# A change to a kernel

A Trainium2 kernel in Tile. Each change is traced through the code before it is run; then its result is given, and at the end why.

## The inputs

From the reference program:

~~~python
D_MODEL = 1024
BATCH = 1
SEQ = 512
DEPTH = 2
N_MIXERS = 2
HEAD_DIM = 128
N_MAIN_HEADS = 12
N_MEM_HEADS = 4
N_MEM = 256
INNER = (N_MAIN_HEADS + N_MEM_HEADS) * HEAD_DIM
MAIN_W = N_MAIN_HEADS * HEAD_DIM
MEM_W = N_MEM_HEADS * HEAD_DIM
RET_KEY_DIM = HEAD_DIM // 2
BLOCK_Q = 128
RET_CHUNK = 128
ROPE_BASE = 10000.0
EPS = 1e-6
NEG = -1e30
FOX_IN = 3 * MAIN_W + N_MAIN_HEADS + MEM_W + INNER
RET_IN = 2 * N_MAIN_HEADS * RET_KEY_DIM + MAIN_W + MEM_W + INNER
N_FOX = len(range(0, DEPTH, N_MIXERS))
N_RET = len(range(1, DEPTH, N_MIXERS))
kernel_name = "fox_retention_interleaved_hybrid"
_drawn_inputs = setup_inputs
def setup_inputs(seed: int = 0) -> dict:
    key = jax.random.key(seed)
    ks = jax.random.split(key, 10)
    f32 = jnp.float32
    x = jax.random.normal(ks[0], (BATCH, SEQ, D_MODEL), f32)
    mem = jax.random.normal(ks[1], (BATCH, N_MEM, D_MODEL), f32)
    norm_g = 1.0 + 0.02 * jax.random.normal(ks[2], (DEPTH, D_MODEL), f32)
    fox_w_in = jax.random.normal(ks[3], (N_FOX, D_MODEL, FOX_IN), f32) * D_MODEL ** -0.5
    fox_b_f = 3.0 + 0.5 * jax.random.normal(ks[4], (N_FOX, N_MAIN_HEADS), f32)
    ret_w_in = jax.random.normal(ks[5], (N_RET, D_MODEL, RET_IN), f32) * D_MODEL ** -0.5
    mem_norm_g = 1.0 + 0.02 * jax.random.normal(ks[6], (D_MODEL,), f32)
    w_mem_kv = jax.random.normal(ks[7], (DEPTH, D_MODEL, 2 * MEM_W), f32) * D_MODEL ** -0.5
    w_out = jax.random.normal(ks[8], (DEPTH, INNER, D_MODEL), f32) * INNER ** -0.5
    final_norm_g = 1.0 + 0.02 * jax.random.normal(ks[9], (D_MODEL,), f32)
    return {"x": x, "mem": mem, "norm_g": norm_g, "fox_w_in": fox_w_in, "fox_b_f": fox_b_f,
            "ret_w_in": ret_w_in, "mem_norm_g": mem_norm_g, "w_mem_kv": w_mem_kv,
            "w_out": w_out, "final_norm_g": final_norm_g}
def setup_inputs(seed=0):
    import zlib
    import numpy as np
    out = dict(_drawn_inputs(seed))
    spreads = {}
    factors = {'norm_g': 2.703, 'mem_norm_g': 8.0, 'final_norm_g': 2.846}
    for name, (base, spread) in spreads.items():
        noise = np.random.default_rng([zlib.crc32(name.encode()), seed]).standard_normal(out[name].shape)
        drawn = base * np.exp(spread * noise) if base else spread * noise
        out[name] = __import__('jax').numpy.asarray(drawn.astype(out[name].dtype))
    for name, factor in factors.items():
        out[name] = (out[name] * factor).astype(out[name].dtype)
    return out
~~~

## The kernel

This version passes the check below. Parts that the changes do not touch are left out, as marked.

~~~python
from contextlib import ExitStack, contextmanager
import math
import concourse.bass as bass
import concourse.tile as tile
from concourse import mybir
from concourse._compat import with_exitstack
F32 = mybir.dt.float32
F32R = mybir.dt.float32r
I32 = mybir.dt.int32
AF = mybir.ActivationFunctionType
ALU = mybir.AluOpType
PSUM = bass.MemoryType.PSUM
DRAM = bass.MemoryType.DRAM
D = 1024
S = 512
NMEM = 256
EPS = 1e-6
NEG_SCALE = -1.0 / math.sqrt(128.0)
BIG = 1e30
BUFS = dict(raw=4, w=4, qk=10, sqs=2, vv=7, gg=8, sz=2, pT=1, dd=5, p=2, cbc=2, km=6, acc=3, s=2, at=3)
TAGS = dict(acc="acc", s="s", t="at", o="at")
MANUAL = ("PE",)
TLS = False
PRIO = (-1, 0, -1, 4)
PBASE = 1000
SPAN5 = 17
SPAN5F = 16
WARM = 13
MAXK = 1.4
WT = 1088
@with_exitstack
def tile_hybrid(ctx, tc, x_in, mem_in, memT_in, g_cols, norm_g, fin_g, b_f, wv0, wp, index, consts, cosT, sinT, dec, out):
    nc = tc.nc
    P = 128
    KD = D // P
    NT = S // P
    cst = ctx.enter_context(tc.tile_pool(name="cst", bufs=1))
    xp = ctx.enter_context(tc.tile_pool(name="xp", bufs=1))
    wpool = ctx.enter_context(tc.tile_pool(name="wpool", bufs=BUFS["w"]))
    work = ctx.enter_context(tc.tile_pool(name="work", bufs=2))
    small = ctx.enter_context(tc.tile_pool(name="small", bufs=4))
    dram = ctx.enter_context(tc.tile_pool(name="dram", bufs=1, space=DRAM))
    psum = ctx.enter_context(tc.tile_pool(name="psum", bufs=1, space=PSUM))
    def ps_at(kind, shape, dt, name):
        tag = TAGS[kind]
        return psum.tile(shape, dt, name=name, tag=tag, bufs=BUFS[tag])
    V, A, G, PE = nc.vector, nc.scalar, nc.gpsimd, nc.tensor
    def mm_group(ps, terms):
        n = len(terms)
        for i, (l, r) in enumerate(terms):
            PE.matmul(ps, lhsT=l, rhs=r, start=(i == 0), stop=(i == n - 1))
    def split3(lh, ll, rh, rl):
        return [(lh, rh), (lh, rl), (ll, rh)]
# ... lines 54 to 56 left out
    def due(chunk):
        saved = tc.cur_priority
        tc.cur_priority = PBASE + int(chunk * 100)
        yield
        tc.cur_priority = saved
    def tile_(tag, shape, dt=F32):
        return work.tile(shape, dt, name=tag, bufs=BUFS[tag])
    csb = cst.tile([P, P], F32, name="csb")
    gc = cst.tile([P, KD], F32, name="gc")
    rbm = cst.tile([P, NMEM], F32, name="rbm")
    ident = csb[:, 0:P]
    nhalf = cst.tile([P, 1], F32, name="nhalf")
    G.memset(nhalf, -0.5)
    eps_t = cst.tile([P, 1], F32, name="eps_t")
    G.memset(eps_t, EPS)
    xt = [xp.tile([P, D], F32, name=f"x{t}") for t in range(NT)]
    hH = xp.tile([P, KD, S], F32R, name="hH")
    hL = xp.tile([P, KD, S], F32R, name="hL")
    km_d = [dram.tile([P, 2, NMEM], F32, name=f"kmd{h}") for h in range(4)]
    vm_d = [dram.tile([P, 2, 512], F32, name=f"vmd{i}") for i in range(2)]
    c_d = dram.tile([12, S], F32, name="c_d")
    st = {}
    def load(ap, tag="vv"):
        t = tile_(tag, [P, D])
        nc.sync.dma_start(out=t, in_=ap)
        return t
    def load_g(ap):
        return load(ap.partition_broadcast(P))
    order = []
    raws, pieces = {}, {}
    nload, nprep = [0], [0]
    def is_v0(key):
        return key[:3] == (0, "v", 0)
    def load_piece():
        i = nload[0]
        if i < len(order):
            key = order[i]
            raw = wpool.tile([P, WT], F32, name="raw", bufs=BUFS["raw"])
            if is_v0(key):
                nc.sync.dma_start(out=raw[:, :1072], in_=wv0[index[key]])
            else:
                nc.sync.dma_start(out=raw[:, :1024], in_=wp[index[key]])
            raws[key] = raw
            nload[0] += 1
    def prep_piece(between=()):
        i = nprep[0]
        if i < len(order):
            key = order[i]
            n = 1072 if is_v0(key) else 1024
            raw = raws.pop(key)
            H = wpool.tile([P, WT], F32R, name="wH", bufs=BUFS["w"])
            L = wpool.tile([P, WT], F32R, name="wL", bufs=BUFS["w"])
            if i == 0:
                V.tensor_copy(out=H[:, :512], in_=raw[:, :512])
                A.copy(out=H[:, 512:n], in_=raw[:, 512:n])
                for f in between:
                    f()
            else:
                A.copy(out=H[:, :n], in_=raw[:, :n])
            V.tensor_tensor(out=L[:, :n], in0=raw[:, :n], in1=H[:, :n].bitcast(F32), op=ALU.subtract)
            pieces[key] = (H, L)
            nprep[0] += 1
            load_piece()
    def retire(*keys):
        for k in keys:
            pieces.pop(k)
            with due(first_use.get(order[min(nprep[0], len(order) - 1)], 0) + PRIO[2]):
                prep_piece()
    retired = []
    def flush_retired():
        retire(*retired)
        retired.clear()
    def split_to(dH, dL, src, scale=None):
        if scale is None:
            A.copy(out=dH, in_=src)
            V.tensor_tensor(out=dL, in0=src, in1=dH.bitcast(F32), op=ALU.subtract)
        else:
            A.activation(dH, src, AF.Copy, scale=scale)
            V.scalar_tensor_tensor(out=dL, in0=src, scalar=scale, in1=dH.bitcast(F32), op0=ALU.mult, op1=ALU.subtract)
    def split_new(tag, src, scale=None):
        H, L = tile_(tag, [P, 512], F32R), tile_(tag, [P, 512], F32R)
        split_to(H, L, src, scale)
        return H, L
    def acc_tile():
        return ps_at("acc", [P, 512], F32, name="acc")
    def rstd_of(src, junk, name):
        ss = small.tile([P, 1], F32, name="ss")
        r = small.tile([P, 1], F32, name="rstd")
        r2 = small.tile([P, 1], F32, name=name, bufs=1)
        A.activation(junk, src, AF.Square, accum_out=ss)
        G.tensor_scalar(out=r, in0=ss, scalar1=1.0 / D, scalar2=EPS, op0=ALU.mult, op1=ALU.add)
        G.tensor_tensor(out=r2, in0=r, in1=nhalf, op=ALU.pow)
        return r2
    def spread(rs, dst):
        pb = ps_at("t", [P, 4, P], F32, name="pt")
        for i, r in enumerate(rs):
            PE.matmul(pb[:, i, :], lhsT=r.to_broadcast([P, P]), rhs=ident, start=True, stop=True)
        n = len(rs)
        A.copy(out=dst[:, :n * P], in_=pb[:, :n, :].rearrange("p n c -> p (n c)"))
    def normed(src, g, dst):
        ss = small.tile([P, 1], F32, name="ss")
        r = small.tile([P, 1], F32, name="rstd")
        r2 = small.tile([P, 1], F32, name="rstd2")
        junk = tile_("vv", [P, D]) if dst is src else dst
        A.activation(junk, src, AF.Square, accum_out=ss)
        G.tensor_scalar(out=r, in0=ss, scalar1=1.0 / D, scalar2=EPS, op0=ALU.mult, op1=ALU.add)
        G.tensor_tensor(out=r2, in0=r, in1=nhalf, op=ALU.pow)
        V.scalar_tensor_tensor(out=dst, in0=src, scalar=r2, in1=g, op0=ALU.mult, op1=ALU.mult)
    def transposes(xn, dests):
        for hf in range(2):
            pt = ps_at("t", [P, 4, P], F32, name="pt")
            for k in range(4):
                c = (hf * 4 + k) * P
                PE.transpose(pt[:, k, :], xn[:, c:c + P], ident)
            for dH, dL, ks in dests(hf):
                split_to(dH, dL, pt[:, ks, :])
    def norm_gen(t, g_key):
        xn = tile_("vv", [P, D])
        normed(xt[t], st[g_key], xn)
        yield
        transposes(xn, lambda hf: [(hH[:, hf * 4:hf * 4 + 4, t * P:(t + 1) * P],
                                    hL[:, hf * 4:hf * 4 + 4, t * P:(t + 1) * P], slice(0, 4))])
        yield
    def f_T(key, done):
        box = {}
        def part(i):
            H, L = pieces[key]
            if i == 0:
                box["ps"] = acc_tile()
            n = 0
            for a, b in ((H, hH), (H, hL), (L, hH)):
                for k in range(KD):
                    if n // 12 == i:
                        PE.matmul(box["ps"], lhsT=a[:, k * P:(k + 1) * P], rhs=b[:, k, :], start=(n == 0), stop=(n == 23))
                    n += 1
            if i == 1:
                done(box["ps"])
                retire(key)
        return [([key], lambda: part(0)), ([], lambda: part(1))]
    def f_q(l, kind, h, scale):
        def done(ps):
            st[l, kind, h] = split_new("qk", ps, scale)
        return f_T((l, kind, h), done)
    def f_z(l, h):
        def done(ps):
            sz = tile_("sz", [P, 512])
            A.activation(sz, ps, AF.Tanh, scale=0.5)
            V.scalar_tensor_tensor(out=sz, in0=sz, scalar=1.0, in1=ps, op0=ALU.add, op1=ALU.mult)
            st[l, "z", h] = sz
        return f_T((l, "z", h), done)
    def f_rot(l, kind, pr):
        def done(ps):
            r, sw = tile_("dd", [P, 512]), tile_("dd", [P, 512])
# ... lines 210 to 213 left out
            with due(now[0] + PRIO[3]):
# ... lines 215 to 217 left out
                for u in range(2):
                    a, b = slice(u * 64, u * 64 + 64), slice(64 - u * 64, 128 - u * 64)
                    H = tile_("qk", [P, 512], F32R)
# ... lines 221 to 224 left out
                    else:
                        L = tile_("qk", [P, 512], F32R)
# ... lines 227 to 231 left out
    def f_v(l, pr):
        keys = [(l, "v", pr, i) for i in range(2)]
        first = l == 0 and pr == 0
        n = 268 if first else 256
        per = 1 if first else 2
        box = {}
        def part(t):
            if t == 0:
                st[l, "v", pr] = [tile_("vv", [P, 4, 256], F32R) for _ in range(2)]
                if first:
                    st["fl"] = small.tile([P, NT, 12], F32, name="fl", bufs=1)
            vH, vL = st[l, "v", pr]
            if t % per == 0:
                box["ps"] = acc_tile()
            ps, u = box["ps"], t % per
            terms = []
            for i, key in enumerate(keys):
                H, L = pieces[key]
                for k4 in range(4):
                    k = i * 4 + k4
                    terms += split3(hH[:, k, t * P:(t + 1) * P], hL[:, k, t * P:(t + 1) * P],
                                    H[:, k4 * n:(k4 + 1) * n], L[:, k4 * n:(k4 + 1) * n])
            mm_group(ps[:, u * 256:u * 256 + n], terms)
            if u == per - 1:
                src = ps[:, :per * 256].rearrange("p (u c) -> p u c", u=per)
                split_to(vH[:, t + 1 - per:t + 1, :], vL[:, t + 1 - per:t + 1, :], src)
                if first:
                    V.tensor_tensor(out=st["fl"][:, t, :], in0=ps[:, 256:268], in1=bfb, op=ALU.add)
            if t == NT - 1:
                retire(*keys)
        return [(keys if t == 0 else [], lambda t=t: part(t)) for t in range(NT)]
    def f_v2(l, prs):
        keys = [(l, "v2", prs[0], i) for i in range(4)]
        box = {}
        def part(t, hf):
            if (t, hf) == (0, 0):
                for pr in prs:
                    st[l, "v", pr] = [tile_("vv", [P, 4, 256], F32R) for _ in range(2)]
            if hf == 0:
                box["ps"] = acc_tile()
            ps = box["ps"]
            ts = slice(t * P, (t + 1) * P)
            for i in (2 * hf, 2 * hf + 1):
                H, L = pieces[keys[i]]
                for k2 in range(2):
                    k, c = 2 * i + k2, slice(k2 * 512, (k2 + 1) * 512)
                    for n, (a, b) in enumerate(split3(hH[:, k, ts], hL[:, k, ts], H[:, c], L[:, c])):
                        PE.matmul(ps, lhsT=a, rhs=b, start=(k == 0 and n == 0), stop=(k == KD - 1 and n == 2))
                if t == NT - 1:
                    retire(keys[i])
            if hf:
                for u, pr in enumerate(prs):
                    vH, vL = st[l, "v", pr]
                    split_to(vH[:, t, :], vL[:, t, :], ps[:, u * 256:(u + 1) * 256])
        return [(keys[2 * hf:2 * hf + 2] if t == 0 else [], lambda t=t, hf=hf: part(t, hf)) for t in range(NT) for hf in range(2)]
    def out_terms(l, pc, heads, t, c0=0, c1=512):
        H, L = pc
        terms = []
        for k2, h in enumerate(heads):
            gH, gL = st[l, "g", h]
            c = slice(k2 * 512 + c0, k2 * 512 + c1)
            terms += split3(gH[:, t * P:(t + 1) * P], gL[:, t * P:(t + 1) * P], H[:, c], L[:, c])
        return terms
    def add_x(ps, t, c0, c1):
        dst = xt[t][:, c0:c1]
        V.tensor_tensor(out=dst, in0=ps, in1=dst, op=ALU.add)
    def out_block(l, pcs, heads, t, hf):
        ps = acc_tile()
        mm_group(ps, sum([out_terms(l, pc, heads[2 * i:2 * i + 2], t) for i, pc in enumerate(pcs)], []))
        add_x(ps, t, hf * 512, hf * 512 + 512)
    def f_out(l, pairs):
# ... lines 303 to 308 left out
                def fn(t=t, hf=hf, keys=keys):
                    for t2 in range(t, t + step):
                        out_block(l, [pieces[k] for k in keys], heads, t2, hf)
                    if t + step == NT:
                        retire(*keys)
                res.append((keys if t == 0 else [], fn))
        return res
    def f_out_last(l, prs, after, fine=False):
        keys = [(l, "o", pr, hf) for hf in range(2) for pr in prs]
        blocks = [(t, c, c + 512) for t in range(NT) for c in (0, 512)]
# ... lines 319 to 322 left out
        def terms(t, c0, c1):
            o = c0 // 512
            return sum([out_terms(l, pieces[l, "o", pr, o], (pr * 2, pr * 2 + 1), t, c0 - o * 512, c1 - o * 512) for pr in prs], [])
        def begin(blk):
            ps = acc_tile()[:, :blk[2] - blk[1]]
            for i, (a, b) in enumerate(terms(*blk)[:early]):
                PE.matmul(ps, lhsT=a, rhs=b, start=(i == 0), stop=False)
            opened[blk] = ps
        def finish(blk):
            ps = opened.pop(blk)
            for i, (a, b) in enumerate(terms(*blk)[early:]):
                PE.matmul(ps, lhsT=a, rhs=b, start=False, stop=(i == 2))
            add_x(ps, *blk)
            after(*blk)
        def fn(t):
            if t == 0:
                for b in ((blocks[0], blocks[2], blocks[1]) if len(prs) > 1 else blocks[:3]):
                    begin(b)
                flush_tail()
            for blk in blocks:
                if blk[0] == t:
                    if blk not in opened:
                        begin(blk)
                    finish(blk)
            if t == NT - 1:
                retired.extend(keys)
        return [(keys if t == 0 else [], lambda t=t: fn(t)) for t in range(NT)]
    def f_km(l, h):
        key = (l, "km", h)
        def fn():
            H, L = pieces[key]
            mT = st["mT"]
            ps = acc_tile()
            terms = []
            for w, c in ((H, 0), (H, 1), (L, 0)):
                for k in range(KD):
                    terms.append((w[:, k * P:(k + 1) * P], mT[k][c]))
            mm_group(ps[:, :NMEM], terms)
            kt = tile_("km" if l == 0 else "qk", [P, 2, NMEM], F32R)
            kn = tile_("dd", [P, 512])
            V.tensor_tensor(out=kn[:, :NMEM], in0=ps[:, :NMEM], in1=rbm, op=ALU.mult)
            split_to(kt[:, 0, :], kt[:, 1, :], kn[:, :NMEM])
            st[l, "km", h] = kt
            retire(key)
        return [([key], fn)]
    def f_vm(l, plan, first=False):
        box = {}
        seen = {}
        def part(steps, final):
            mT = st["mT"]
            if first and steps[0][0] == 0:
                H, L = pieces[l, "vm", 0]
                for _, b in steps:
                    box[b] = acc_tile()
                for w, halves in ((H, (0, 1)), (L, (0,))):
                    for _, b in steps:
                        for k2 in range(2):
                            for c in halves:
                                PE.matmul(box[b], lhsT=mT[k2][c][:, b * P:(b + 1) * P], rhs=w[:, k2 * 512:(k2 + 1) * 512],
                                          start=(w is H and k2 == 0 and c == 0), stop=False)
                retire((l, "vm", 0))
                steps = []
            for i, b in steps:
                H, L = pieces[l, "vm", i]
                if b not in box:
                    box[b] = acc_tile()
                n = 0
                for k2 in range(2):
                    k = 2 * i + k2
                    for a, w in split3(mT[k][0][:, b * P:(b + 1) * P], mT[k][1][:, b * P:(b + 1) * P],
                                       H[:, k2 * 512:(k2 + 1) * 512], L[:, k2 * 512:(k2 + 1) * 512]):
                        PE.matmul(box[b], lhsT=a, rhs=w, start=(i == 0 and n == 0), stop=(i == 3 and n == 5))
                        n += 1
                seen[i] = seen.get(i, 0) + 1
                if seen[i] == 2:
                    retire((l, "vm", i))
            if final:
                if l == 1:
                    vm = [t[:, :1024].rearrange("p (b c) -> p b c", b=2) for t in pt_tiles()]
                else:
                    vm = [tile_("vv", [P, 2, 512], F32R) for _ in range(2)]
                for b in range(2):
                    split_to(vm[0][:, b, :], vm[1][:, b, :], box[b], st["mr"][b])
                st[l, "vm"] = vm
        res, used = [], set()
        for steps in plan:
            keys = [(l, "vm", i) for i, _ in steps if i not in used]
            keys = list(dict.fromkeys(keys))
            used.update(i for i, _ in steps)
            res.append((keys, lambda steps=steps, f=steps is plan[-1]: part(steps, f)))
        return res
    def spill():
        for h in range(4):
            nc.sync.dma_start(out=km_d[h], in_=st[1, "km", h].bitcast(F32))
        for c in range(2):
            nc.sync.dma_start(out=vm_d[c], in_=st[1, "vm"][c].bitcast(F32))
    def km_load():
        for h in range(4):
            kt = tile_("km", [P, 2, NMEM], F32R)
            G.dma_start(out=kt, in_=km_d[h])
            st[1, "km", h] = kt
        for nm, ap in (("cos", cosT), ("sin", sinT)):
            st[nm] = tile_("km", [P, 512])
            nc.sync.dma_start(out=st[nm], in_=ap)
    def vm_load():
        vm = [tile_("vv", [P, 2, 512], F32R) for _ in range(2)]
        for c in range(2):
            G.dma_start(out=vm[c], in_=vm_d[c])
        st[1, "vm"] = vm
    def gate(l, h, o_ps):
        sz = st[l, "z", h]
        V.scalar_tensor_tensor(out=sz, in0=o_ps, scalar=0.5, in1=sz, op0=ALU.mult, op1=ALU.mult)
        st[l, "g", h] = split_new("gg", sz)
    def pt_tiles():
        return [work.tile([P, 1664], F32R, name=n, bufs=BUFS["pT"]) for n in ("pTH", "pTL")]
    def g_mem(l, h):
        qH, qL = st[l, "qm", h]
        km = st[l, "km", h]
        vH, vL = st[l, "vm"]
        ps = {}
        def score(ii):
# ... lines 444 to 447 left out
            nm = small.tile([P, 2], F32, name="nm")
            V.tensor_reduce(out=nm, in_=s, op=ALU.min, axis=mybir.AxisListType.X)
            p = tile_("p", [P, 2, 256])
            sm = small.tile([P, 2], F32, name="sm")
            for u in range(2):
                A.activation(p[:, u, :], s[:, u, :], AF.Exp, bias=nm[:, u:u + 1], scale=-1.0, accum_out=sm[:, u:u + 1])
            rs = small.tile([P, 2], F32, name="rs")
# ... lines 455 to 458 left out
        def trans(ii):
            p = ps[ii]
            pt = ps_at("t", [P, 2, 2, P], F32, name="pt")
            for u in range(2):
                for m in range(2):
                    PE.transpose(pt[:, m, u, :], p[:, u, m * P:(m + 1) * P], ident)
            c = slice(ii * 256, (ii + 1) * 256)
            split_to(pHv[:, :, c], pLv[:, :, c], pt.rearrange("p m u c -> p m (u c)"))
# ... lines 467 to 485 left out
    PTB = [0, 384, 768, 1152]
    def pv(o, v, u, pH, pL, js):
        vH, vL = v
        for j in js:
            c = slice(PTB[j] + j * P, PTB[j] + S)
            for i, (a, b) in enumerate(split3(vH[:, j, u * P:(u + 1) * P], vL[:, j, u * P:(u + 1) * P], pH[:, c], pL[:, c])):
                PE.matmul(o[:, j * P:], lhsT=a, rhs=b, start=(j == 0 and i == 0), stop=(j == NT - 1 and i == 2))
    def g_fox(l, h):
        pr, u = h // 2, h % 2
        ctm = st["ctm"]
        ps = {}
        cbc = tile_("cbc", [P, 512])
        nc.sync.dma_start(out=cbc, in_=c_d[h:h + 1, :].broadcast_to([P, S]))
        def score(i):
# ... lines 500 to 502 left out
            dd = tile_("dd", [P, 512])
# ... lines 504 to 508 left out
            nm = small.tile([P, 1], F32, name="nm")
# ... lines 510 to 512 left out
            sm = small.tile([P, 1], F32, name="sm")
            A.activation(p[:, :n], dd[:, :n], AF.Exp, bias=nm, scale=-1.0, accum_out=sm)
            rs = small.tile([P, 1], F32, name="rs")
# ... lines 516 to 518 left out
        def trans(i):
            p = ps[i]
            pt = ps_at("t", [P, 4, P], F32, name="pt")
            for j in range(i + 1):
                PE.transpose(pt[:, j, :], p[:, j * P:(j + 1) * P], ident)
            c0 = min(i, 1) * P
            view = [T[:, c0:c0 + 1536].rearrange("p (j r) -> p j r", r=384)[:, :i + 1, i * P - c0:(i + 1) * P - c0]
                    for T in (pH, pL)]
            split_to(view[0], view[1], pt[:, :i + 1, :])
# ... lines 528 to 552 left out
        def score(j):
            qH, qL = st[l, "q", h]
            k = st[l, "k", h][:, j * P:(j + 1) * P]
            n = S - j * P
            s = ps_at("s", [P, 512], F32, name="s")
            mm_group(s[:, :n], [(k, qH[:, j * P:]), (k, qL[:, j * P:])])
            p = tile_("p", [P, 512])
            V.tensor_tensor(out=p[:, :n], in0=s[:, :n], in1=dtab[:, :n], op=ALU.mult)
            c = slice(PTB[j] + j * P, PTB[j] + S)
            split_to(pH[:, c], pL[:, c], p[:, :n])
# ... lines 563 to 570 left out
        sq = tile_("p", [P, 512])
# ... lines 572 to 585 left out
        mm_group(sb, [(ones, x) for x in parts])
        y, t = tile_("dd", [P, 512]), tile_("dd", [P, 512])
        A.activation(y, sb, AF.Abs_reciprocal_sqrt, bias=eps_t, scale=1.0 / 128)
        A.activation(t, y, AF.Square)
        V.scalar_tensor_tensor(out=t, in0=sb, scalar=128 * EPS, in1=t, op0=ALU.add, op1=ALU.mult)
# ... lines 591 to 594 left out
        V.scalar_tensor_tensor(out=sz, in0=o, scalar=-0.25 / 128, in1=sz, op0=ALU.mult, op1=ALU.mult)
        V.tensor_tensor(out=sz, in0=sz, in1=y, op=ALU.mult)
# ... lines 597 to 600 left out
    def g_forget():
        def sm(name, dt=F32):
            return small.tile([P, NT, 12], dt, name=name, bufs=1)
        fl = st["fl"]
        ab, e, d, s2, lf = sm("ab"), sm("fe"), sm("fd"), sm("fs2"), sm("lf")
        V.tensor_scalar(out=ab, in0=fl, scalar1=-1.0, scalar2=None, op0=ALU.mult)
        V.tensor_tensor(out=ab, in0=ab, in1=fl, op=ALU.max)
        A.activation(e, ab, AF.Exp, scale=-1.0)
        V.tensor_scalar(out=d, in0=e, scalar1=2.0, scalar2=None, op0=ALU.add)
        V.reciprocal(out=d, in_=d)
        V.tensor_tensor(out=d, in0=d, in1=e, op=ALU.mult)
        V.tensor_tensor(out=s2, in0=d, in1=d, op=ALU.mult)
        V.tensor_scalar(out=e, in0=s2, scalar1=1.0 / 17, scalar2=None, op0=ALU.mult)
        for c in (15, 13, 11, 9, 7, 5, 3):
            V.scalar_tensor_tensor(out=e, in0=e, scalar=1.0 / c, in1=s2, op0=ALU.add, op1=ALU.mult)
        V.scalar_tensor_tensor(out=e, in0=e, scalar=1.0, in1=d, op0=ALU.add, op1=ALU.mult)
        V.tensor_scalar(out=fl, in0=fl, scalar1=0.0, scalar2=None, op0=ALU.min)
        V.scalar_tensor_tensor(out=lf, in0=e, scalar=-2.0, in1=fl, op0=ALU.mult, op1=ALU.add)
# ... lines 619 to 621 left out
        ps = ps_at("t", [P, NT, 12], F32, name="pt")
# ... lines 623 to 628 left out
        V.tensor_copy(out=ctm, in_=ps)
        st["ctm"] = ctm
        yield
        pc = ps_at("t", [P, NT, P], F32, name="pt")
        for t in range(NT):
            PE.transpose(pc[:12, t, :], ctm[:, t, :], ident)
        cT = tile_("dd", [P, 512])
        A.copy(out=cT[:12, :], in_=pc[:12].rearrange("p t c -> p (t c)"))
        nc.sync.dma_start(out=c_d, in_=cT[:12, :])
        yield
    OFF = dict(
        mem=(0, 1, 2, 3, 5, 6),
        fox=(0, 1, 2, 3, 4, 5, 7, 8),
        ret=(0, 1, 2, 3, 5, 6, 8, 9),
        retn=(0, 1, 2, 3, 5, 6, 8.8, 9.8),
        ret2=(0, 1, 2, 3, 5, 6, 8.8, 12),
        forget=(0, 2, 3),
        norm=(0, 2),
        memr=(0, 2.4),
        xload=(0, 1, 2, 3, 4),
    )
    GEN = dict(mem=g_mem, fox=g_fox, ret=g_ret, retn=g_ret, ret2=g_ret, forget=g_forget, norm=norm_gen, memr=lambda: memr_gen(), xload=lambda: xload_gen())
    cycles = []
    tail_jobs = []
    def flush_tail():
        for f in tail_jobs:
            f()
        tail_jobs.clear()
    def cycle(fillers, jobs=(), start=None, mode=None, last=False):
        cycles.append((fillers, jobs, start, mode, last))
    def attn_jobs(kind, l, heads, gap, base=0.0):
        return [(kind, (l, h), base + i * gap) for i, h in enumerate(heads)]
    def start_mem():
        nc.scalar.dma_start(out=gc, in_=g_cols)
        src = [tile_("vv", [P, 4, NMEM]) for _ in range(2)]
        rows = [tile_("vv", [P, D]) for _ in range(2)]
        nc.sync.dma_start(out=src[0], in_=memT_in[0])
        load_piece()
        nc.sync.dma_start(out=src[1], in_=memT_in[1])
        for _ in range(BUFS["raw"] - 1):
            load_piece()
        nc.sync.dma_start(out=csb, in_=consts[:, 0:P])
        for b in range(2):
            nc.sync.dma_start(out=rows[b], in_=mem_in[b * P:(b + 1) * P, :])
        st["msrc"], st["mrows"] = src, rows
        mT = [[tile_("gg", [P, 2, NMEM], F32R) for _ in range(2)] for _ in range(4)]
        st["mTt"] = mT
        st["mT"] = [(m[0][:, k, :], m[1][:, k, :]) for m in mT for k in range(2)]
    def mem_split(k):
        dH, dL = st["mT"][k]
        split_to(dH, dL, st["msrc"][k // 4][:, k % 4, :], gc[:, k:k + 1])
    def first_splits():
        ends = []
        for k in range(2):
            (dH, dL), src, g = st["mT"][k], st["msrc"][0][:, k, :], gc[:, k:k + 1]
            A.activation(dH, src, AF.Copy, scale=g)
            ends.append(lambda dH=dH, dL=dL, src=src, g=g: V.scalar_tensor_tensor(
                out=dL, in0=src, scalar=g, in1=dH.bitcast(F32), op0=ALU.mult, op1=ALU.subtract))
        prep_piece(ends)
    def memr_gen():
        st["mr"] = [rstd_of(st["mrows"][b], st["mrows"][b], f"mr{b}") for b in range(2)]
        yield
        spread(st["mr"], rbm)
        yield
    def xload_gen():
        st["g", 0] = load_g(norm_g[0])
        yield
        for t in range(NT):
            nc.sync.dma_start(out=xt[t], in_=x_in[t * P:(t + 1) * P, :])
            yield
    def build_layer(l):
        late = []
        M = "fox" if l == 0 else "ret"
        fq = (lambda pr: f_q(0, "q", pr * 2, NEG_SCALE) + f_q(0, "k", pr * 2, None) +
              f_q(0, "q", pr * 2 + 1, NEG_SCALE) + f_q(0, "k", pr * 2 + 1, None)) if l == 0 else (
              lambda pr: f_rot(1, "q", pr) + f_rot(1, "k", pr))
        qm = [f_q(l, "qm", h, NEG_SCALE) for h in range(4)]
        cycle(f_v(l, 0) + qm[0] + qm[1], start=("lead", l))
        f0 = fq(0)
        cycle(f_z(l, 12) + f_z(l, 13) + qm[2] + qm[3] + (f0[:2] if l else []),
              attn_jobs("mem", l, (0, 1), 4) + ([] if l else [("forget", (), 0)]), start=("mem", l))
        cycle((f0[2:] if l else []) + f_z(l, 14) + f_z(l, 15) + ([] if l else f0), attn_jobs("mem", l, (2, 3), 4),
              mode=6 if l else None)
        v2 = {pr: f_v2(l, (pr, pr + 1)) for pr in (1, 3)}
        for pr in range(6):
            f = v2[pr][4:] if pr in v2 else []
            z0, z1 = f_z(l, pr * 2), f_z(l, pr * 2 + 1)
            nq = fq(pr + 1) if pr < 5 else []
            if pr == 0:
                f = f + z0 + z1 + nq[:-2] + f_out(l, (6, 7)) + nq[-2:] + v2[1][:4]
            elif pr in (2, 4):
                o = f_out(l, (pr - 2, pr - 1))
                if pr == 2:
                    f = f + z0 + z1 + nq[:-2] + o + nq[-2:] + v2[3][:4]
                elif l == 0:
                    f = f + z0 + z1 + nq[:4] + o[:4] + nq[4:] + o[4:]
                else:
                    f, late = z0 + z1 + nq + o[:4], o[4:]
            elif pr == 5:
                f = f_v(l, 5) + (z0 + z1 + f_out(l, (4,)) if l == 0 else z0 + late + z1)
            elif l == 0:
                f = f + z0 + z1 + nq
            else:
                f = f + nq + z0 + z1
            heads = (pr * 2, pr * 2 + 1)
            if l == 0:
                cycle(f, attn_jobs("fox", l, heads, 6), mode=SPAN5F if pr == 5 else None, last=pr == 5)
            else:
                base = 4 if pr == 0 else 0
                cycle(f, attn_jobs("ret2" if pr in (1, 3) else "retn" if pr < 5 else "ret", l, heads, 7, base),
                      mode=SPAN5 if pr == 5 else 14 + base, last=pr == 5)
    cycle(f_vm(1, [[(i, 0), (i, 1)] for i in range(4)], first=True) +
          sum([f_km(1, h) for h in range(4)], []), [("memr", (), 1.5), ("xload", (), 0.5)], mode=8)
    cycle(sum([f_km(0, h) for h in range(4)], []) + f_vm(0, [[(i, 0), (i, 1)] for i in range(4)]),
          [("norm", (t, ("g", 0)), 2.0 * t) for t in range(NT)], start="x", mode=9)
    build_layer(0)
    cycle(f_out_last(0, (5,), lambda *a: None), [("norm", (t, ("g", 1)), t + 0.5) for t in range(NT)],
          start="l1", mode=4)
    build_layer(1)
    fin = {}
    def after1(t, c0, c1):
        last = t == NT - 1
        rows = slice(t * P, (t + 1) * P)
        src, g = xt[t][:, c0:c1], st["g", 2]
        if c0 == 0:
            fin[t] = tile_("vv", [P, D])
        y = fin[t]
        def one(name):
            return small.tile([P, 1], F32, name=name, bufs=4)
        junk = tile_("dd", [P, 512])[:, :c1 - c0]
        if last and c0 > 0:
            r = one("rstdf")
# ... lines 761 to 775 left out
        A.activation(junk, src, AF.Square, scale=1.0 / 32, accum_out=ss)
# ... lines 777 to 779 left out
        G.tensor_tensor(out=r, in0=ss, in1=fin[t, "r"] if c0 else eps_t, op=ALU.add)
# ... lines 781 to 785 left out
        r2 = one("rstd2")
        G.tensor_tensor(out=r2, in0=r, in1=nhalf, op=ALU.pow)
        def scale():
            V.scalar_tensor_tensor(out=y, in0=xt[t], scalar=r2, in1=g, op0=ALU.mult, op1=ALU.mult)
            nc.sync.dma_start(out=out[rows, :], in_=y)
# ... lines 791 to 794 left out
        for keys, _ in fillers:
# ... lines 796 to 798 left out
    def emit():
# ... lines 800 to 802 left out
        warm = tile_("dd", [P, 512], F32R)
        V.memset(warm.bitcast(F32), 0.0)
        A.activation(small.tile([P, 1], F32, name="ss"), eps_t, AF.Copy, scale=1.0)
        wps = acc_tile()
        for i in range(WARM):
            PE.matmul(wps, lhsT=warm[:, :P], rhs=warm, start=(i == 0), stop=(i == WARM - 1))
        with tc.manual_schedule(engines={mybir.EngineType.DVE, mybir.EngineType.Pool, mybir.EngineType.Activation}):
            for i in range(4):
# ... lines 811 to 815 left out
                    first_splits()
        carry = []
        for ci, (fillers, jobs, start, mode, last) in enumerate(cycles):
            if start == ("lead", 0):
                spill()
                lead.close()
                tro = tile_("dd", [P, 2 * P])
                tc.keep_in_program_order(nc.sync.dma_start(out=tro, in_=consts[:, P:3 * P]))
                tc.keep_in_program_order(A.copy(out=tri, in_=tro[:, :P]))
                tc.keep_in_program_order(A.copy(out=ones, in_=tro[:, P:]))
                nc.sync.dma_start(out=bfb, in_=b_f.partition_broadcast(P))
            elif start == "l1":
                st["g", 1] = load_g(norm_g[1])
            elif start == "end":
                st["g", 2] = load_g(fin_g)
                end.enter_context(tc.manual_schedule(engines={mybir.EngineType.DVE, mybir.EngineType.Pool, mybir.EngineType.Activation}))
            elif start == ("lead", 1):
                km_load()
            elif start == ("mem", 1):
                vm_load()
            nF = len(fillers)
            ev = []
            for kind, args, base in jobs:
                box = {}
                def step(kind=kind, args=args, box=box):
                    if "g" not in box:
                        box["g"] = GEN[kind](*args)
                    with due(now[0] + PRIO[0]):
                        next(box["g"])
# ... lines 845 to 850 left out
            if start == "l1":
                ev.append([nF + 1.2, flush_retired])
            ev = sorted(carry + ev, key=lambda e: e[0])
            for c in range(nF):
                with due(now[0] + PRIO[1]):
                    fillers[c][1]()
                now[0] += 1
                while ev and ev[0][0] < c + 1:
                    ev.pop(0)[1]()
            carry = []
            if last:
                tail_jobs.extend(e[1] for e in ev[-1:])
                for e in ev[:-1]:
                    e[1]()
            else:
                carry = [[p - nF, f] for p, f in ev]
    end = ExitStack()
    tri = cst.tile([P, P], F32R, name="tri")
    ones = cst.tile([P, P], F32R, name="ones")
    bfb = cst.tile([P, 12], F32, name="bfb")
    engines = {"PE": mybir.EngineType.PE, "ACT": mybir.EngineType.Activation, "DVE": mybir.EngineType.DVE,
               "POOL": mybir.EngineType.Pool}
    with tc.manual_schedule(engines={engines[e] for e in MANUAL}):
        emit()
        end.close()
def _tcols(w, c):
    return w[:, c:c + 128].reshape(8, 128, 128).transpose(1, 0, 2).reshape(128, 1024)
def _vcols(w, cols, kper):
    import numpy as np
    a = np.concatenate([w[:, c0:c1] for c0, c1 in cols], axis=1)
    n = a.shape[1]
    a = a.reshape(8 // kper, kper, 128, n).transpose(0, 2, 1, 3)
    return [x.reshape(128, kper * n) for x in a]
def _orows(w, pr, hf):
    return _cat([w[h * 128:(h + 1) * 128, hf * 512:(hf + 1) * 512] for h in (pr * 2, pr * 2 + 1)])
def _cat(xs):
    import numpy as np
    return np.concatenate(xs, axis=1)
def kernel(x, mem, norm_g, fox_w_in, fox_b_f, ret_w_in, mem_norm_g, w_mem_kv, w_out, final_norm_g):
# ... lines 890 to 894 left out
    pcs, index = [], {}
    def add(a, *key):
        index[key] = len(pcs)
        pcs.append(a)
    wv0 = _vcols(fw, [(3072, 3328), (4608, 4620)], 4)
    for l, w, q0, k0, v0, m0, z0 in ((0, fw, 0, 1536, 3072, 4620, 5132), (1, rw, 0, 768, 1536, 3072, 3584)):
# ... lines 901 to 920 left out
        for pr in range(8):
            for hf in range(2):
                add(_orows(wo[l], pr, hf), l, "o", pr, hf)
    wp = np.stack(pcs)
    pos = np.arange(512, dtype=np.float32)
    inv = (1.0 / (np.float32(10000.0) ** (np.arange(32, dtype=np.float32) / np.float32(32)))).astype(np.float32)
    ang = (inv[:, None] * pos[None, :]).astype(np.float32)
    cos, sin = np.cos(ang), np.sin(ang)
    cosT = np.concatenate([cos] * 4, axis=0).astype(np.float32)
    sinT = np.concatenate([-sin, sin] * 2, axis=0).astype(np.float32)
    lg = np.log1p(-np.exp2(-5.0 - np.arange(12, dtype=np.float64)))
    diff = np.arange(512)[None, :] - np.arange(128)[:, None]
    dec = np.where(diff[None] >= 0, 0.125 * np.exp(lg[:, None, None] * np.maximum(diff, 0)[None]), 0.0).astype(np.float32)
    idx = np.arange(128)
    consts = np.concatenate([np.eye(128), (idx[:, None] <= idx[None, :]).astype(np.float64), np.ones((128, 128))],
                            axis=1).astype(np.float32)
    xs, ms = np.asarray(x)[0], np.asarray(mem)[0]
    memT = ms.T.reshape(2, 4, 128, 256).transpose(0, 2, 1, 3)
    gcols = np.asarray(mem_norm_g).reshape(8, 128).T
    ins = [("x", xs), ("mem", ms), ("memT", memT), ("gcols", gcols), ("norm_g", np.asarray(norm_g)),
           ("final_norm_g", np.asarray(final_norm_g)),
           ("fox_b_f", np.asarray(fox_b_f)[0]), ("wv0", np.stack(wv0)), ("wp", wp),
           ("consts", consts), ("cosT", cosT), ("sinT", sinT), ("dec", dec)]
    nc = bacc.Bacc("TRN2", target_bir_lowering=False, num_devices=1, dynamic_dma_scratch_size=4096)
    arrays, aps = {}, []
    for name, a in ins:
        a = np.ascontiguousarray(a)
        arrays[f"in_{name}_dram"] = a
        aps.append(nc.dram_tensor(f"in_{name}_dram", a.shape, mybir.dt.from_np(a.dtype), kind="ExternalInput").ap())
    o = nc.dram_tensor("out_0_dram", (512, 1024), F32, kind="ExternalOutput").ap()
    xa, ma, mta, gca, ng, fg, bf, v0, wpa, ca, ct, st, de = aps
    with tile.TileContext(nc, schedule_with_timeline_sim=TLS) as tc:
        tile_hybrid(tc, xa, ma, mta, gca, ng, fg, bf, v0, wpa, index, ca, ct, st, de, o)
    r = run_bass_kernel_spmd(nc, [arrays], core_ids=[0])
    return r.results[0]["out_0_dram"][None]
~~~

## The check

Each version is built for the chip and then run in the instruction-level simulator with its race detector on. The run must end, and the outputs must be finite and agree with the reference within bounds. A version can fail by a data race, a semaphore race, a deadlock, NaN or inf, wrong values, a read of memory that it has not written, or a refusal by the build. The simulator fills memory that was never written with NaN and refuses most reads of bytes that still belong to an earlier tile. Tile gives a tile its slot at its first write; tiles of one tag take their slots in the order in which the code first writes them, while other ready work may be reordered; a deadlock over slots is found when the kernel is built. The race detector takes semaphore waits and drains, with what follows from them, as order. Queue order serves between TensorE's matmuls and transposes, except in the row-tile case below; on another engine it does not order a compute instruction's write after an earlier compute instruction's read, whatever the distance. It also counts as data races, when nothing orders them, two engines on one PSUM bank and 32-partition quadrant, reads included; two matmuls from different row tiles of one tiling mode into one bank and quadrant; and two Pool instructions in which different Q7 cores both read or both write the same 16 partitions, the cores being counted from each operand's start partition. A wait on an engine's compute instruction covers its earlier compute instructions. Most reads of SBUF or PSUM bytes last written under another tensor's name are refused, padding included.

## Change 1, to the kernel above

~~~diff
--- before.py
+++ after.py
@@ -29,7 +29,7 @@
 MAXK = 1.4
 WT = 1088
 @with_exitstack
-def tile_hybrid(ctx, tc, x_in, mem_in, memT_in, g_cols, norm_g, fin_g, b_f, wv0, wp, index, consts, cosT, sinT, dec, out):
+def tile_hybrid(ctx, tc, x_in, memT_in, g_cols, norm_g, fin_g, b_f, wv0, wp, index, consts, cosT, sinT, dec, out):
     nc = tc.nc
     P = 128
     KD = D // P
@@ -65,6 +65,7 @@
     gc = cst.tile([P, KD], F32, name="gc")
     rbm = cst.tile([P, NMEM], F32, name="rbm")
     ident = csb[:, 0:P]
+    ones = cst.tile([P, P], F32R, name="ones")
     nhalf = cst.tile([P, 1], F32, name="nhalf")
     G.memset(nhalf, -0.5)
     eps_t = cst.tile([P, 1], F32, name="eps_t")
@@ -94,6 +95,9 @@
             raw = wpool.tile([P, WT], F32, name="raw", bufs=BUFS["raw"])
             if is_v0(key):
                 nc.sync.dma_start(out=raw[:, :1072], in_=wv0[index[key]])
+            elif i == 0:
+                for c in (0, 512):
+                    nc.sync.dma_start(out=raw[:, c:c + 512], in_=wp[index[key], :, c:c + 512])
             else:
                 nc.sync.dma_start(out=raw[:, :1024], in_=wp[index[key]])
             raws[key] = raw
@@ -358,29 +362,36 @@
                 for k in range(KD):
                     terms.append((w[:, k * P:(k + 1) * P], mT[k][c]))
             mm_group(ps[:, :NMEM], terms)
-            kt = tile_("km" if l == 0 else "qk", [P, 2, NMEM], F32R)
-            kn = tile_("dd", [P, 512])
-            V.tensor_tensor(out=kn[:, :NMEM], in0=ps[:, :NMEM], in1=rbm, op=ALU.mult)
-            split_to(kt[:, 0, :], kt[:, 1, :], kn[:, :NMEM])
-            st[l, "km", h] = kt
             retire(key)
+            def finish():
+                kt = tile_("km" if l == 0 else "qk", [P, 2, NMEM], F32R)
+                kn = tile_("dd", [P, 512])
+                V.tensor_tensor(out=kn[:, :NMEM], in0=ps[:, :NMEM], in1=rbm, op=ALU.mult)
+                split_to(kt[:, 0, :], kt[:, 1, :], kn[:, :NMEM])
+                st[l, "km", h] = kt
+            if (l, h) == (1, 0):
+                st["kmfin"] = finish
+            else:
+                finish()
         return [([key], fn)]
     def f_vm(l, plan, first=False):
         box = {}
         seen = {}
         def part(steps, final):
             mT = st["mT"]
-            if first and steps[0][0] == 0:
-                H, L = pieces[l, "vm", 0]
-                for _, b in steps:
-                    box[b] = acc_tile()
+            if first and steps[0][0] < 2:
+                i = steps[0][0]
+                H, L = pieces[l, "vm", i]
+                if i == 0:
+                    for _, b in steps:
+                        box[b] = ps_at("s", [P, 512], F32, name="s")
                 for w, halves in ((H, (0, 1)), (L, (0,))):
-                    for _, b in steps:
-                        for k2 in range(2):
+                    for k2 in range(2):
+                        for _, b in steps:
                             for c in halves:
-                                PE.matmul(box[b], lhsT=mT[k2][c][:, b * P:(b + 1) * P], rhs=w[:, k2 * 512:(k2 + 1) * 512],
-                                          start=(w is H and k2 == 0 and c == 0), stop=False)
-                retire((l, "vm", 0))
+                                PE.matmul(box[b], lhsT=mT[2 * i + k2][c][:, b * P:(b + 1) * P], rhs=w[:, k2 * 512:(k2 + 1) * 512],
+                                          start=(i == 0 and w is H and k2 == 0 and c == 0), stop=False)
+                retire((l, "vm", i))
                 steps = []
             for i, b in steps:
                 H, L = pieces[l, "vm", i]
@@ -397,13 +408,18 @@
                 if seen[i] == 2:
                     retire((l, "vm", i))
             if final:
-                if l == 1:
-                    vm = [t[:, :1024].rearrange("p (b c) -> p b c", b=2) for t in pt_tiles()]
+                def finish():
+                    if l == 1:
+                        vm = [t[:, :1024].rearrange("p (b c) -> p b c", b=2) for t in pt_tiles()]
+                    else:
+                        vm = [tile_("vv", [P, 2, 512], F32R) for _ in range(2)]
+                    for b in range(2):
+                        split_to(vm[0][:, b, :], vm[1][:, b, :], box[b], st["mr"][b])
+                    st[l, "vm"] = vm
+                if first:
+                    st["vmfin"] = finish
                 else:
-                    vm = [tile_("vv", [P, 2, 512], F32R) for _ in range(2)]
-                for b in range(2):
-                    split_to(vm[0][:, b, :], vm[1][:, b, :], box[b], st["mr"][b])
-                st[l, "vm"] = vm
+                    finish()
         res, used = [], set()
         for steps in plan:
             keys = [(l, "vm", i) for i, _ in steps if i not in used]
@@ -644,7 +660,7 @@
         ret2=(0, 1, 2, 3, 5, 6, 8.8, 12),
         forget=(0, 2, 3),
         norm=(0, 2),
-        memr=(0, 2.4),
+        memr=(0, 2.6, 3.6),
         xload=(0, 1, 2, 3, 4),
     )
     GEN = dict(mem=g_mem, fox=g_fox, ret=g_ret, retn=g_ret, ret2=g_ret, forget=g_forget, norm=norm_gen, memr=lambda: memr_gen(), xload=lambda: xload_gen())
@@ -661,16 +677,17 @@
     def start_mem():
         nc.scalar.dma_start(out=gc, in_=g_cols)
         src = [tile_("vv", [P, 4, NMEM]) for _ in range(2)]
-        rows = [tile_("vv", [P, D]) for _ in range(2)]
-        nc.sync.dma_start(out=src[0], in_=memT_in[0])
+        nc.sync.dma_start(out=src[0][:, :2, :], in_=memT_in[0, :, :2, :])
+        load_piece()
+        nc.sync.dma_start(out=src[0][:, 2:, :], in_=memT_in[0, :, 2:, :])
         load_piece()
         nc.sync.dma_start(out=src[1], in_=memT_in[1])
-        for _ in range(BUFS["raw"] - 1):
+        nc.sync.dma_start(out=csb, in_=consts[:, 0:P])
+        st["ones"] = tile_("dd", [P, P])
+        nc.sync.dma_start(out=st["ones"], in_=consts[:, 2 * P:3 * P])
+        for _ in range(BUFS["raw"] - 2):
             load_piece()
-        nc.sync.dma_start(out=csb, in_=consts[:, 0:P])
-        for b in range(2):
-            nc.sync.dma_start(out=rows[b], in_=mem_in[b * P:(b + 1) * P, :])
-        st["msrc"], st["mrows"] = src, rows
+        st["msrc"] = src
         mT = [[tile_("gg", [P, 2, NMEM], F32R) for _ in range(2)] for _ in range(4)]
         st["mTt"] = mT
         st["mT"] = [(m[0][:, k, :], m[1][:, k, :]) for m in mT for k in range(2)]
@@ -686,9 +703,31 @@
                 out=dL, in0=src, scalar=g, in1=dH.bitcast(F32), op0=ALU.mult, op1=ALU.subtract))
         prep_piece(ends)
     def memr_gen():
-        st["mr"] = [rstd_of(st["mrows"][b], st["mrows"][b], f"mr{b}") for b in range(2)]
+        A.copy(out=ones, in_=st["ones"])
+        sq = [tile_("vv", [P, 4, NMEM]) for _ in range(2)]
+        for i in range(2):
+            A.activation(sq[i], st["msrc"][i], AF.Square)
+        G.tensor_tensor(out=sq[0], in0=sq[0], in1=sq[1], op=ALU.add)
+        G.tensor_tensor(out=sq[0][:, :2, :], in0=sq[0][:, :2, :], in1=sq[0][:, 2:, :], op=ALU.add)
+        G.tensor_tensor(out=sq[0][:, 0, :], in0=sq[0][:, 0, :], in1=sq[0][:, 1, :], op=ALU.add)
+        sh = tile_("dd", [P, 2, NMEM], F32R)
+        split_to(sh[:, 0, :], sh[:, 1, :], sq[0][:, 0, :])
+        yield
+        pb = ps_at("t", [P, 2, 16], F32, name="pt")
+        ss2 = small.tile([P, 2, 1], F32, name="ss2", bufs=1)
+        st["mr"] = []
+        for b in range(2):
+            mm_group(pb[:, b, :], [(sh[:, c, b * P:(b + 1) * P], ones[:, :16]) for c in range(2)])
+        A.copy(out=ss2, in_=pb[:, :, 0:1])
+        for b in range(2):
+            r, r2 = small.tile([P, 1], F32, name="rstd"), small.tile([P, 1], F32, name=f"mr{b}", bufs=1)
+            G.tensor_scalar(out=r, in0=ss2[:, b, :], scalar1=1.0 / D, scalar2=EPS, op0=ALU.mult, op1=ALU.add)
+            G.tensor_tensor(out=r2, in0=r, in1=nhalf, op=ALU.pow)
+            st["mr"].append(r2)
+        st["vmfin"]()
         yield
         spread(st["mr"], rbm)
+        st["kmfin"]()
         yield
     def xload_gen():
         st["g", 0] = load_g(norm_g[0])
@@ -738,7 +777,7 @@
                 cycle(f, attn_jobs("ret2" if pr in (1, 3) else "retn" if pr < 5 else "ret", l, heads, 7, base),
                       mode=SPAN5 if pr == 5 else 14 + base, last=pr == 5)
     cycle(f_vm(1, [[(i, 0), (i, 1)] for i in range(4)], first=True) +
-          sum([f_km(1, h) for h in range(4)], []), [("memr", (), 1.5), ("xload", (), 0.5)], mode=8)
+          sum([f_km(1, h) for h in range(4)], []), [("memr", (), 1.2), ("xload", (), 0.5)], mode=8)
     cycle(sum([f_km(0, h) for h in range(4)], []) + f_vm(0, [[(i, 0), (i, 1)] for i in range(4)]),
           [("norm", (t, ("g", 0)), 2.0 * t) for t in range(NT)], start="x", mode=9)
     build_layer(0)
@@ -819,10 +858,9 @@
             if start == ("lead", 0):
                 spill()
                 lead.close()
-                tro = tile_("dd", [P, 2 * P])
-                tc.keep_in_program_order(nc.sync.dma_start(out=tro, in_=consts[:, P:3 * P]))
-                tc.keep_in_program_order(A.copy(out=tri, in_=tro[:, :P]))
-                tc.keep_in_program_order(A.copy(out=ones, in_=tro[:, P:]))
+                tro = tile_("dd", [P, P])
+                tc.keep_in_program_order(nc.sync.dma_start(out=tro, in_=consts[:, P:2 * P]))
+                tc.keep_in_program_order(A.copy(out=tri, in_=tro))
                 nc.sync.dma_start(out=bfb, in_=b_f.partition_broadcast(P))
             elif start == "l1":
                 st["g", 1] = load_g(norm_g[1])
@@ -866,7 +904,6 @@
                 carry = [[p - nF, f] for p, f in ev]
     end = ExitStack()
     tri = cst.tile([P, P], F32R, name="tri")
-    ones = cst.tile([P, P], F32R, name="ones")
     bfb = cst.tile([P, 12], F32, name="bfb")
     engines = {"PE": mybir.EngineType.PE, "ACT": mybir.EngineType.Activation, "DVE": mybir.EngineType.DVE,
                "POOL": mybir.EngineType.Pool}
@@ -937,7 +974,7 @@
     xs, ms = np.asarray(x)[0], np.asarray(mem)[0]
     memT = ms.T.reshape(2, 4, 128, 256).transpose(0, 2, 1, 3)
     gcols = np.asarray(mem_norm_g).reshape(8, 128).T
-    ins = [("x", xs), ("mem", ms), ("memT", memT), ("gcols", gcols), ("norm_g", np.asarray(norm_g)),
+    ins = [("x", xs), ("memT", memT), ("gcols", gcols), ("norm_g", np.asarray(norm_g)),
            ("final_norm_g", np.asarray(final_norm_g)),
            ("fox_b_f", np.asarray(fox_b_f)[0]), ("wv0", np.stack(wv0)), ("wp", wp),
            ("consts", consts), ("cosT", cosT), ("sinT", sinT), ("dec", dec)]
@@ -948,8 +985,8 @@
         arrays[f"in_{name}_dram"] = a
         aps.append(nc.dram_tensor(f"in_{name}_dram", a.shape, mybir.dt.from_np(a.dtype), kind="ExternalInput").ap())
     o = nc.dram_tensor("out_0_dram", (512, 1024), F32, kind="ExternalOutput").ap()
-    xa, ma, mta, gca, ng, fg, bf, v0, wpa, ca, ct, st, de = aps
+    xa, mta, gca, ng, fg, bf, v0, wpa, ca, ct, st, de = aps
     with tile.TileContext(nc, schedule_with_timeline_sim=TLS) as tc:
-        tile_hybrid(tc, xa, ma, mta, gca, ng, fg, bf, v0, wpa, index, ca, ct, st, de, o)
+        tile_hybrid(tc, xa, mta, gca, ng, fg, bf, v0, wpa, index, ca, ct, st, de, o)
     r = run_bass_kernel_spmd(nc, [arrays], core_ids=[0])
     return r.results[0]["out_0_dram"][None]
~~~

### Trace

1. Hunks in order.
- The signature drops `mem_in`.
- `ones` (cst, [128,128] F32R) is declared earlier.
- `load_piece` splits piece 0 into two 512-column DMAs.
- `f_km` retires before its finish, and (1,0)'s finish becomes `st["kmfin"]`.
- `f_vm` handles i=0 and i=1 on the early path, puts `box` in PSUM tag `s`, and for `first` defers its finish to `st["vmfin"]`.
- `memr` offsets become (0, 2.6, 3.6).
- `start_mem` splits `src[0]`, loads ones into a `dd` tile and drops the rows.
- `memr_gen` computes sums of squares from `msrc` (vv, dd, PSUM `at`, small `ss2`).
- The `memr` base becomes 1.2.
- `tro` shrinks to [128,128].
- The old `ones` declaration and the host's `mem` entry go.

2. Arguments. The host list has x, memT, gcols, norm_g, final_norm_g, fox_b_f, wv0, wp, consts, cosT, sinT, dec: 12 entries. The unpack names 12: `xa, mta, gca, ng, fg, bf, v0, wpa, ca, ct, st, de`. The call passes them in signature order with `index` between `wpa` and `ca`. No printed use of `mem_in` remains.

3. Piece 0. Is every byte that `prep_piece` reads written? The DMAs write columns 0:512 and 512:1024; prep reads `raw[:, :512]` and `raw[:, 512:n]` with n=1024. The first use in the cycles is (1,"vm",0), not a v0 key. `wp[index[key], :, c:c + 512]` is [128,512], which matches. Load count: 1 + 1 + (4-2) = 4 raws for 4 slots, the former count.

4. `src[0]`: `[:, :2, :]` and `[:, 2:, :]` together cover all 4 chunks; `memT_in[0, :, :2, :]` is [128,2,256]. `first_splits` reads k=0,1, which lie in the first half. All later readers find both halves written.

5. `f_vm` by hand. i=0: `box[0]`, `box[1]` take the two `s` banks. The order is H: k2=0, b=0, c=0 (start), c=1; b=1, c=0 (start), c=1; then k2=1; then L with c=0. Each bank gets exactly one start, as its first matmul: `start=(i == 0 and w is H and k2 == 0 and c == 0)`. i=1: start is false throughout and the stationary side is `mT[2 + k2]`, paired with piece 1's weights. Per b that is 2 k2 values times 3 terms, the same products as `split3`. `retire((l, "vm", i))` runs once and `steps = []` skips the general loop. i=2,3: `box` exists; start needs i==0, so none; stop comes at i=3, n=5. `seen` reaches 2 and retires each once. Separate banks mean one `first_mm` cannot clear the other group's bits, which the Trainium skill's PSUM page limits to the bank and its written quadrants.

6. PSUM slots. Tags: acc 3, s 2, at 3, eight banks. In the first cycle only `box` uses `s`; warm-up uses one acc. Could the held km0 accumulator starve km1? km0 holds one acc until `kmfin`; three slots exist and nothing else holds one for long. `pb` [128,2,16] and spread's `pt` take two of the three `at` slots. No slot wait depends on a later instruction.

7. Event times. nF = 4 + 4 = 8 and mode=8; the conversion from base and offset to position is in left-out lines of `emit`. With the plain sum the positions are 1.2, 3.8, 4.8. The loop runs filler c, then events below c+1. Step 0 follows filler 1, step 1 follows filler 3, step 2 follows filler 4. Is `st["vmfin"]` set by step 1? Filler 3 is `plan[-1]`, so yes. `st["kmfin"]` is set by filler 4, before step 2. Filler 5 (km h=1) finishes at once and reads `rbm`, which `spread(st["mr"], rbm)` has written by then. Three offsets match three yields.

8. Does the deferred finish leave a reader ahead? `spill()` at ("lead",0) reads `st[1,"km",0]` and `st[1,"vm"]`, both set in the first cycle. `box` is bound when `finish` runs, after the stop matmul. The pTH/pTL tiles are still first written by these splits, before the spill and before later attention tiles.

9. Sum of squares. memT chunk k holds feature k*128+p for 256 rows. `sq[0] += sq[1]` folds 8 chunks to 4, then `:2` plus `2:` gives 2, then 0 plus 1 gives one [128,256]. Each in-place add has its output equal to in0 exactly; in1 is disjoint from the output. All are SBUF operands from partition 0 on Pool, so each core stays on its own 16 partitions. `msrc` is not scaled by `gc`, so the squares are of raw mem, as the former statistic was.

10. `sh` is [128,2,256] F32R, 2048 bytes, the `dd` size; halves 0 and 1 are written by A.copy and the V subtract. The matmul takes lhsT `sh[:, c, b*128:(b+1)*128]` and rhs `ones[:, :16]`: output [128 rows, 16], each column the partition sum, high plus low part. Row r of block b lands on partition r, which is what both `vm` scaling and `spread` expect. Do two groups in one bank clash? Group b=0 is complete before b=1's start; that start clears bits, not data, so column 0 of b=0 survives.

11. `A.copy(out=ss2, in_=pb[:, :, 0:1])` is ScalarE reading PSUM, [128,2,1] both sides. Pool then reads only `ss2` in SBUF, so GpSimd never touches PSUM. The factor 1/D plus EPS and pow -0.5 are as in `rstd_of`. Splitting into high and low parts keeps the rounding loss small.

12. `ones` writer: a DMA fills `st["ones"]`, `A.copy(out=ones, in_=st["ones"])` casts it, and the only printed reader before the retention layer is the pb matmul, a step later. The columns `2 * P:3 * P` of `consts` are `np.ones`. `tro` now reads `P:2 * P`, the triangle, and fills all of `tri`.

13. Tags in SBUF. vv (7): src0, src1, g0, sq0, sq1 make five, then xn and the two layer-0 vm tiles; msrc's last readers are the splits and squares. dd (5): ones, warm, sh, kn; all drain. qk: four kt as before, merely allocated after the retire. Could the earlier `retire(key)` make a cycle? The prep waits for weight slots whose readers are matmuls issued before it, and for its raw DMA; neither waits for the kt splits. PE in program order waits at pb for `sh`, whose producers need only `msrc`.

14. Space. Printed tags: cst about 2.7 KB, xp 49152, wpool 12*4352 = 52224, work about 115 KB. The total is near the top and some small tiles and `sqs` shapes are left out, so it cannot be formed. The added persistent tile is `ss2`, 8 bytes before padding; `ones` only moves, and rows were existing vv slots. A refusal over that sliver cannot be excluded by the printed lines.

15. Weighing. No printed step gives a fault. The riskiest new access is the pb read feeding both `mr` scales: it is closed by `mm_group(pb[:, b, :], ...)` covering both blocks before `A.copy(out=ss2, ...)`. The deferred closures are closed by filler 3 and filler 4 preceding their events. The remaining doubts are the SBUF margin and the unseen timing lines. The forecast is a pass.

Verdict before the run: it passes the check (chance of passing: 86 in 100).

### Result

The version passed the check. It also gave the right result on a Trainium2 chip.

## Why change 1 passed

A near version read memory that it had not written, or went out of bounds:

~~~text
RuntimeError: Attempt to read data for sbuf tensor rbm_77 (id: 8) accessed memory that's uninitialized
~~~

From that version to this one:

~~~diff
--- before.py
+++ after.py
@@ -363,10 +363,15 @@
                     terms.append((w[:, k * P:(k + 1) * P], mT[k][c]))
             mm_group(ps[:, :NMEM], terms)
-            kt = tile_("km" if l == 0 else "qk", [P, 2, NMEM], F32R)
-            kn = tile_("dd", [P, 512])
-            V.tensor_tensor(out=kn[:, :NMEM], in0=ps[:, :NMEM], in1=rbm, op=ALU.mult)
-            split_to(kt[:, 0, :], kt[:, 1, :], kn[:, :NMEM])
-            st[l, "km", h] = kt
             retire(key)
+            def finish():
+                kt = tile_("km" if l == 0 else "qk", [P, 2, NMEM], F32R)
+                kn = tile_("dd", [P, 512])
+                V.tensor_tensor(out=kn[:, :NMEM], in0=ps[:, :NMEM], in1=rbm, op=ALU.mult)
+                split_to(kt[:, 0, :], kt[:, 1, :], kn[:, :NMEM])
+                st[l, "km", h] = kt
+            if (l, h) == (1, 0):
+                st["kmfin"] = finish
+            else:
+                finish()
         return [([key], fn)]
     def f_vm(l, plan, first=False):
@@ -723,4 +728,5 @@
         yield
         spread(st["mr"], rbm)
+        st["kmfin"]()
         yield
     def xload_gen():
~~~

The passing order is easiest to break at `rbm`, which `spread(st["mr"], rbm)` writes and every `f_km` finish reads.

With the printed offsets and a plain sum of base and offset, the last `memr` step stands at 1.2 + 3.6 = 4.8. It is therefore emitted after filler 4, which is `f_km(1, 0)`. In the kernel before the change it stood at 1.5 + 2.4 = 3.9, before filler 4.

Filler 4 now only runs its matmuls, calls `retire(key)` and stores `st["kmfin"]`. The multiply by `rbm` comes with `st["kmfin"]()`, after the spread. `f_km(1, 1)` is filler 5, so it may finish at once.

The near version kept the multiply inside filler 4. No write of `rbm` came before that read in program order, so there was none for it to depend on. The message names exactly that tensor: uninitialized `rbm_77`.

The rule comes from the code and the message together: the write must be emitted before the read. The conversion from base and offset to position is in left-out lines, and the message agrees with the plain sum. `st["vmfin"]` likewise runs in the 3.8 step, after `st["mr"]` is filled and after filler 3 has set it.

The trace in hindsight. The forecast was right. Step 7 decided it: it put the steps at 1.2, 3.8 and 4.8, found both closures set before their calls, and had `rbm` written before filler 5. It rested on a plain sum, since the conversion lines are left out, and it said so. It did not spell out that an immediate finish in filler 4 would read `rbm` unwritten. Step 14's open doubt, the SBUF total that it could not form, is settled by the pass: the build took the kernel. The unseen timing lines of step 7 are settled too, for this order of events.

To carry over. When a job's event offsets move its write of a shared tile later, place each reader among the numbered fillers. Every reader emitted before the new position must be deferred behind the write, as `st["kmfin"]` is here.
